# A change to a kernel

A Trainium2 kernel in raw Bass. Each change is traced through the code before it is run; then its result is given, and at the end why.

## The inputs

From the reference program:

~~~python
D_MODEL = 1024
BATCH = 1
SEQ = 512
DEPTH = 1
DEC_BATCH = 8
DEC_SEQ = 16
PAST_LEN = 1024
CHUNK = 64
GM_CHUNK = 128
GM_HEADS = 8
GM_HEAD_DIM = 128
GM_WIDTH = GM_HEADS * GM_HEAD_DIM
SSD_HEADS = 16
SSD_HEAD_DIM = 64
SSD_WIDTH = SSD_HEADS * SSD_HEAD_DIM
SSD_GROUPS = 2
SSD_STATE = 128
CONV_W = 4
CONV_DIM = SSD_WIDTH + 2 * SSD_GROUPS * SSD_STATE
D_MIX = GM_WIDTH + SSD_WIDTH
D_IN_PROJ = 2 * GM_WIDTH + SSD_WIDTH + CONV_DIM + SSD_HEADS
D_FF = 2816
N_MOD = 9
EPS = 1e-6
kernel_name = "hymba_gmlp_ssd_macaron_adaln_stream"
_drawn_inputs = setup_inputs
def setup_inputs(seed: int = 0) -> dict:
    key = jax.random.key(seed)
    ks = jax.random.split(key, 25)
    f32 = jnp.float32
    def nrm(k, shape, s):
        return jax.random.normal(k, shape, f32) * s
    dt0 = jnp.exp(jax.random.uniform(ks[17], (DEPTH, SSD_HEADS), f32, math.log(1e-3), math.log(1e-1)))
    return {
        "x_prompt": nrm(ks[0], (BATCH, SEQ, D_MODEL), 1.0),
        "x_sample": nrm(ks[1], (DEC_BATCH, DEC_SEQ, D_MODEL), 1.0),
        "state_ssm": nrm(ks[2], (DEPTH, DEC_BATCH, SSD_HEADS, SSD_HEAD_DIM, SSD_STATE), 0.1),
        "state_conv": nrm(ks[3], (DEPTH, DEC_BATCH, CONV_W - 1, CONV_DIM), 0.5),
        "c_prompt": nrm(ks[4], (BATCH, D_MODEL), 1.0),
        "c_sample": nrm(ks[5], (DEC_BATCH, D_MODEL), 1.0),
        "w_ada": nrm(ks[6], (DEPTH, D_MODEL, N_MOD * D_MODEL), 0.5 * D_MODEL ** -0.5),
        "b_ada": nrm(ks[7], (DEPTH, N_MOD * D_MODEL), 0.02),
        "norm_g": 1.0 + nrm(ks[8], (DEPTH, 3, D_MODEL), 0.02),
        "ffn_w1": nrm(ks[9], (DEPTH, 2, D_MODEL, 2 * D_FF), D_MODEL ** -0.5),
        "ffn_w2": nrm(ks[10], (DEPTH, 2, D_FF, D_MODEL), D_FF ** -0.5),
        "w_in": nrm(ks[11], (DEPTH, D_MODEL, D_IN_PROJ), D_MODEL ** -0.5),
        "gm_norm_g": 1.0 + nrm(ks[12], (DEPTH, GM_WIDTH), 0.02),
        "gm_ws": nrm(ks[13], (DEPTH, GM_HEADS, GM_CHUNK, GM_CHUNK), GM_CHUNK ** -0.5),
        "gm_b": 1.0 + nrm(ks[14], (DEPTH, GM_HEADS, GM_CHUNK), 0.02),
        "conv_w": nrm(ks[15], (DEPTH, CONV_W, CONV_DIM), CONV_W ** -0.5),
        "conv_b": nrm(ks[16], (DEPTH, CONV_DIM), 0.02),
        "dt_bias": dt0 + jnp.log(-jnp.expm1(-dt0)),
        "a_log": jnp.log(jax.random.uniform(ks[18], (DEPTH, SSD_HEADS), f32, 1.0, 16.0)),
        "d_skip": 1.0 + nrm(ks[19], (DEPTH, SSD_HEADS), 0.1),
        "ssd_norm_g": 1.0 + nrm(ks[20], (DEPTH, SSD_WIDTH), 0.02),
        "w_out": nrm(ks[21], (DEPTH, D_MIX, D_MODEL), D_MIX ** -0.5),
        "final_norm_g": 1.0 + nrm(ks[22], (D_MODEL,), 0.02),
        "w_ada_final": nrm(ks[23], (D_MODEL, 2 * D_MODEL), 0.5 * D_MODEL ** -0.5),
        "b_ada_final": nrm(ks[24], (2 * D_MODEL,), 0.02),
    }
def setup_inputs(seed=0):
    import zlib
    import numpy as np
    out = dict(_drawn_inputs(seed))
    spreads = {}
    factors = {'gm_norm_g': 8.398,
     'gm_b': 46.035,
     'd_skip': 5.295,
     'ssd_norm_g': 32.939,
     'final_norm_g': 2.875,
     'b_ada_final': 2.833}
    for name, (base, spread) in spreads.items():
        noise = np.random.default_rng([zlib.crc32(name.encode()), seed]).standard_normal(out[name].shape)
        drawn = base * np.exp(spread * noise) if base else spread * noise
        out[name] = __import__('jax').numpy.asarray(drawn.astype(out[name].dtype))
    for name, factor in factors.items():
        out[name] = (out[name] * factor).astype(out[name].dtype)
    return out
~~~

## The kernel

This version passes the check below. Parts that the changes do not touch are left out, as marked.

~~~python
from contextlib import ExitStack
import concourse.bass as bass
from concourse import mybir
F32 = mybir.dt.float32
F32R = mybir.dt.float32r
ACT = mybir.ActivationFunctionType
ALU = mybir.AluOpType
AX = mybir.AxisListType
P = 128
D_MODEL = 1024
SEQ = 512
DEC_BATCH = 8
# ... lines 13 to 15 left out
BANK = 512
TT = TOK // P
ST = TT - 1
KD = D_MODEL // P
# ... lines 20 to 72 left out
def trunk_program(nc, x_prompt, x_sample, state_ssm, state_conv, c_prompt, c_sample, w_ada, b_ada, norm_g,
# ... lines 74 to 96 left out
    ident = sb("ident", [P, P])
# ... lines 98 to 100 left out
    after = sb("after", [P, 2, P])
    after_r = sb("after_r", [P, 2, P], F32R)
    stream_of = sb("stream_of", [P, DEC_BATCH])
    rT = sb("rT", [P, TOK])
    ssum = sb("ssum", [P, TOK])
    sq = sb("sq", [P, TOK])
    tmp = [sb(f"tmp{i}", [P, TOK]) for i in range(2)]
# ... lines 108 to 197 left out
    y_row = sb("y_row", [P, TT, D_MODEL], stack=reg)
    reg.close()
    acc = [ps("acc0", 2 * BANK), ps("acc1", 2 * BANK)]
    pB = ps("pB", 2 * BANK)
    pC = ps("pC", 2 * BANK)
# ... lines 203 to 232 left out
    x_ready = sem("x_ready")
    hhi_ready, hid_ready = sem("hhi_ready"), sem("hid_ready")
    sq_ready, sq_added = sem("sq_ready"), sem("sq_added")
    rms_mm, rms_sqrt, rcol_ready, r_tr, rinv_ready = (
        sem("rms_mm"), sem("rms_sqrt"), sem("rcol_ready"), sem("r_tr"), sem("rinv_ready"))
# ... lines 238 to 272 left out
    z_tr, z_rowed, row_done, y_out = sem("z_tr"), sem("z_rowed"), sem("row_done"), sem("y_out")
# ... lines 274 to 293 left out
    SPLIT = 2 * P
    LATE = ST - 1
    LATE_ROWS = [(h, c) for c in (2, 3, ST) for h in range(2)]
    HALF_ROWS = LATE_ROWS + [(h, c) for h in range(2) for c in range(2)]
    banks = [t[:, i * BANK:(i + 1) * BANK] for t in (acc[0], acc[1], pB, pC) for i in range(2)]
    LATE_BANK = (2, 3, 4, 5, 6, 1, 0, 7)
    EARLY_BANK = (4, 5)
    z_bank_out, sum_bank = banks[2], banks[3]
    R_TURNS = 8
# ... lines 303 to 369 left out
        for _ in range(kh):
# ... lines 371 to 474 left out
    ADDED0 = (0, 0, KD - 1, 2 * KD - 1, 3 * KD - 2)
# ... lines 476 to 480 left out
    def _(sp):
# ... lines 482 to 612 left out
        for n, (h, c) in enumerate(HALF_ROWS):
# ... lines 614 to 616 left out
            sp.dma_start(dst, y_row[:, c, cols]).then_inc(y_out, 16)
        sp.wait_ge(y_out, 16 * len(HALF_ROWS))
    @block.gpsimd
    def _(pool):
# ... lines 621 to 625 left out
        st.done(nc.gpsimd.affine_select(out=ident[:, :], in_=ident[:, :], pattern=[[-1, P]],
                                        compare_op=ALU.not_equal, fill=1.0, base=0, channel_multiplier=1))
# ... lines 628 to 642 left out
        def first_product(j):
            f = FIRST_TILE[j]
            st.done(nc.gpsimd.tensor_tensor(out=hn_f(f)[:, SEQ:TOK], in0=xT[:, f * TOK + SEQ:(f + 1) * TOK],
                                            in1=rT[:, SEQ:TOK], op=ALU.mult))
        def norm_samples(m, used0, shift, scale):
# ... lines 648 to 657 left out
            for j in range(KD):
# ... lines 659 to 687 left out
                st.done(nc.gpsimd.tensor_tensor(out=t, in0=t, in1=rT[:, SEQ:TOK], op=ALU.mult))
                to = tv
                if m == 1:
                    to = by_stream(tmp[f % 2][:, SEQ:TOK])
# ... lines 692 to 711 left out
        def v_store(i):
            pool.wait_ge(vn_ready, i + 1)
            pool.dma_start(gm_v_sample[0].rearrange("b t d -> (b t) d")[:, bass.ds(i * P, P)],
                           xadd[:, ST * P:TT * P]).then_inc(v_out, 16)
# ... lines 716 to 722 left out
        def z_samples(f):
            pool.wait_ge(x_ready, 2 * KD + f + 1)
            wait(pool, z_tr, f - 1)
            nc.gpsimd.tensor_tensor(out=by_stream(tmp[f % 2][:, SEQ:TOK]),
# ... lines 727 to 732 left out
    def _(pe):
        mm = nc.tensor.matmul
        def unit(n, i, hi, lo, k_ready, ks=None):
# ... lines 736 to 741 left out
            for k in ks:
                k_ready(k)
                for t, (w, a) in enumerate(((wh, hi), (wh, lo), (wl, hi))):
                    for h in range(2):
                        last = mm(acc[p][:, h * BANK:h * BANK + HALF], w[:, k, :],
# ... lines 747 to 750 left out
        def unit_by_halves(n, i, hi, lo, k_ready):
# ... lines 752 to 755 left out
            for h in range(2):
                for k in range(kt):
                    if h == 0:
                        k_ready(k)
                    for t, (w, a) in enumerate(((wh, hi), (wh, lo), (wl, hi))):
                        last = mm(half(acc[p], h), w[:, k, :], a[:, k * TOK + h * HALF:k * TOK + (h + 1) * HALF],
# ... lines 762 to 765 left out
        def dt_rows(k):
            for t, a in enumerate((hn_hi, hn_lo)):
                for h in range(2):
                    mm(pC[0:2 * QUAD, h * BANK:h * BANK + HALF], dtw[:, k, :],
# ... lines 770 to 781 left out
        def mean_square(m):
            out = pC
            j = LAST_SQUARE.get(m)
            pe.wait_ge(sq_added, ADDED0[m] + KD - (j is not None))
            for c in range(TT):
                last = mm(out[:, c * P:(c + 1) * P], ssum[:, c * P:(c + 1) * P], ones_mean[:, 0:1].broadcast_to([P, P]),
                          start=(c in (0, ST)), stop=(j is None and c >= ST - 1))
            if j is not None:
                for c in range(TT):
# ... lines 791 to 794 left out
                    last = mm(out[:, c * P:(c + 1) * P], sq[:, c * P:(c + 1) * P],
                              ones_mean[:, 0:1].broadcast_to([P, P]), start=False, stop=(c >= ST - 1))
            last.then_inc(rms_mm, 1)
        def spread_r(m):
            pe.wait_ge(rcol_ready, m + 1)
            out = pC if m else acc[0]
            for c in (ST, *range(ST)):
                last = nc.tensor.transpose(out[:, c * P:(c + 1) * P], rcol[:, c:c + 1].broadcast_to([P, P]), ident[:, :])
                if c == ST:
                    last.then_inc(r_tr, 1)
            last.then_inc(r_tr, 1)
        def to_tokens(out, src, used, v):
            wait(pe, used, v)
            for c in range(TT):
                last = nc.tensor.transpose(out[:, c * P:(c + 1) * P], src[:, c * P:(c + 1) * P], ident[:, :])
            return last
        def cond_rows(bank, raw):
            for k in range(KD):
                q = k % (P // QUAD)
                last = mm(ch_rows[bank][q * QUAD:(q + 1) * QUAD, :], c_f32[:, k, :], kxn(raw, KD, ADA_COLS)[:, k, :],
                          start=(k < P // QUAD), stop=(k >= KD - P // QUAD))
            last.then_inc(ch_mm, 1)
        def chunk_cols(i, m, bank, row):
            pe.wait_ge(ch_row, i + (m + 1))
            for f in range(2):
                last = mm(ch_cols[bank][:, f * NSTR:(f + 1) * NSTR], row[:, f * P:(f + 1) * P], quadsum[:, 0:NSTR],
                          start=True, stop=True)
            last.then_inc(ch_tr, 1)
        def first_rows(s):
            wait(pe, ch_row, s - 1)
# ... lines 825 to 832 stand in the diff
            for f in range(KD):
# ... lines 834 to 844 stand in the diff
        mm(pB[:, BANK + P:BANK + P + N_PAR], p_row[0:N_PAR, :], ident[0:N_PAR, 0:N_PAR],
           start=True, stop=True).then_inc(par_tr, 1)
        pe.wait_ge(xt_done, TT)
        spread_r(0)
        pe.wait_ge(c_used, 1)
        first_rows(0)
        pe.wait_ge(quads_done, 2)
        def duo_rows(duo):
            for j in range(2):
# ... lines 854 to 858 left out
            for kk in range(KQ):
                for j in range(2):
                    for kh in range(2):
                        k, q = kh * KQ + kk, 2 * j + kh
                        last = mm(q_rows[lane_of(duo)][q * QUAD:(q + 1) * QUAD, :], c_f32[:, k, :],
                                  kxn(duo_raw(duo, j), KD, ADA_COLS)[:, k, :], start=(kk == 0), stop=(kk == KQ - 1))
            last.then_inc(d_mm, 1)
        def duo_cols(duo):
# ... lines 867 to 870 left out
            for t in range(2):
                last = nc.tensor.transpose(q_cols[lane][:, t * P:(t + 1) * P],
                                           srow[:, lane * ADA_COLS + t * P:lane * ADA_COLS + (t + 1) * P], ident[:, :])
# ... lines 874 to 877 left out
        def keep_clock(n):
            for _ in range(n):
                mm(acc[1][:, 0:2 * P], ident[:, :], upto[:, :, :].rearrange("p a b -> p (a b)"), start=True, stop=True)
        def plain_first(fi):
# ... lines 882 to 884 left out
            for j, k in enumerate(order):
# ... lines 886 to 896 left out
                for d, lo, a in gate_up:
# ... lines 898 to 904 left out
                    for h in range(2):
                        last = mm(half(acc[d], h), w, a[:, k * TOK + h * HALF:k * TOK + (h + 1) * HALF],
# ... lines 907 to 909 left out
        def plain_pair(fi, p):
            b = BLK_PAIR[p]
            for d in range(2):
                for odd in range(2):
# ... lines 914 to 918 left out
                    for kk in range(KQ):
                        k = odd * KQ + kk
                        for t, (w, a) in enumerate(((whi_, hn_hi), (whi_, hn_lo), (wlo_, hn_hi))):
                            for h in range(2):
                                last = mm(half(acc[d], h), w[:, kk * P:(kk + 1) * P],
# ... lines 924 to 926 left out
        def product(fi, b, out, block, first, groups=None):
            pe.wait_ge(blk_lo, fi * NB + b + 1)
            whi_, wlo_ = (slot_of(fi, b, lo, WB) for lo in range(2))
            for kk in range(KQ):
# ... lines 931 to 933 left out
                for t, (w, a) in enumerate(((whi_, a_hi), (whi_, a_lo), (wlo_, a_hi))):
                    last = mm(out, w[:, kk * P:(kk + 1) * P], a, start=(first and kk == 0 and t == 0),
# ... lines 936 to 973 left out
        def first_downs(fi, part):
# ... lines 975 to 977 left out
            for stretch in range(2):
                for d in range(3 if third else 2):
# ... lines 980 to 996 left out
                    for k, t, h in left:
                        last = mm(a[h], w[t // 2][:, k, :],
# ... lines 999 to 1002 left out
        def late_z(f):
            pe.wait_ge(prod_ready, 3 * KD + f + 1)
            pe.wait_ge(tms_ready, 3 * KD + f + 2)
            if f == 0:
                pe.wait_ge(down_used, (2 * len(PARTS) - 1) * KD + LATE_BANK.index(2) + 1)
            wait(pe, z_rowed, f)
            for i in range(LATE):
                last = nc.tensor.transpose(z_bank_out[:, i * P:(i + 1) * P], tmp[f % 2][:, SPLIT + i * P:SPLIT + (i + 1) * P],
                                           ident[:, :])
# ... lines 1012 to 1020 stand in the diff
            for i in range(n):
                mm(sum_bank[:, i * P:(i + 1) * P], ssum[:, (c0 + i) * P:(c0 + i + 1) * P],
                   ones_mean[:, 0:1].broadcast_to([P, P]), start=(i == 0), stop=False)
            pe.wait_ge(sq_ready, squared)
            for i in range(n):
                last = mm(sum_bank[:, i * P:(i + 1) * P], sq[:, (c0 + i) * P:(c0 + i + 1) * P],
                          ones_mean[:, 0:1].broadcast_to([P, P]), start=False, stop=(i == n - 1))
            last.then_inc(rms_mm, 1)
        def shift_row(kind):
            for f in range(KD):
                v = sh_wide[:, f * P:(f + 1) * P] if kind else modc[:, 9 * KD + f, 0:1].broadcast_to([P, P])
                last = nc.tensor.transpose(shift_rows[kind][:, f * P:(f + 1) * P], v, ident[:, :])
            last.then_inc(r_tr, 1)
        def last_downs():
# ... lines 1035 to 1037 left out
            def down_of(d, ks, a, c, n):
                w = [slot_as(1, BLK_DOWN[part] + d, lo) for lo in range(2)]
                for k in ks:
                    for t in range(3):
                        last = mm(a[:, 0:n], w[t // 2][:, k, :], (hid_hi, hid_lo)[t % 2][:, k * TOK + c:k * TOK + c + n],
                                  start=(k == 0 and t == 0), stop=(k == kt - 1 and t == 2))
                return last
            def late(d, ks):
                return down_of(d, ks, banks[LATE_BANK[d]], SPLIT, TOK - SPLIT)
            def early(d):
                if d < 2:
                    pe.wait_ge(down_used, used0 + LATE_BANK.index(EARLY_BANK[d]) + 1)
                else:
                    pe.wait_ge(x_ready, 3 * KD + d - 1)
                down_of(d, range(kt), banks[EARLY_BANK[d % 2]], 0, SPLIT).then_inc(half_done, 1)
            pe.wait_ge(hid_ready, ready + kt - 1)
            pe.wait_ge(down_used, used0)
            pe.wait_ge(d_sum, DUOS)
            for d in range(5):
                pe.wait_ge(blk_lo, b + d + 1)
                late(d, range(kt - 1))
            pe.wait_ge(hid_ready, ready + kt)
            for d in range(5):
                late(d, (kt - 1,)).then_inc(blk_done, 1)
            pe.wait_ge(c_sum, 3 * (wino_before(1, N_PAIR - 1) + 1))
            pe.wait_ge(silu_done, 2 * N_PAIR)
# ... lines 1064 to 1097 stand in the diff
        def down(fi, part, d):
            b, kt, a = BLK_DOWN[part] + d, PARTS[part], down_halves(fi, part, d)
            before = (fi * len(PARTS) + part) * KD
            pe.wait_ge(blk_lo, fi * NB + b + 1)
            if d == 1:
                pe.wait_ge(c_sum, 3 * (wino_before(fi, PART0[part] + kt - 1) + 1))
            else:
                wait(pe, down_used, before + max(d - 1 - int(third_beside(fi, part) and d < 5), 0))
            halves_first = part == len(PARTS) - 1 and d == KD - 1
            w = [slot_as(fi, b, lo) for lo in range(2)]
            ks = [(k, t, h) for k in range(kt) for t in range(3) for h in range(2)]
            if halves_first:
                ks.sort(key=lambda x: x[2])
            for k, t, h in ks:
                if d == 0 and t == 0 and h == 0 and k in (0, kt - 1):
                    pe.wait_ge(hid_ready, fi * N_PAIR + PART0[part] + (kt if k else kt - 1))
                last = mm(a[h], w[t // 2][:, k, :],
# ... lines 1115 to 1148 left out
        def state_columns(js):
            for j in js:
                last = mm(pB[:, BANK + j * 24:BANK + j * 24 + P], st_row[0:24, j * P:(j + 1) * P], ident[0:24, :],
# ... lines 1152 to 1166 left out
        def conv_tr_tile(p, i, j, src=None):
            pe.wait_ge(xcv_ready, i * 2 + (j + 1))
            to_tokens(pB, tmp[p] if src is None else src, conv_tr_used, i * 2 + j).then_inc(conv_tr, 1)
# ... lines 1170 to 1179 left out
        for c in range(TT):
            last = mm(pC[:, c * QUAD:(c + 1) * QUAD], sq[0:2 * QUAD, c * P:(c + 1) * P], quadsum[0:2 * QUAD, :],
# ... lines 1182 to 1194 left out
        for j in range(CT):
            dst = (acc[(U_Z + 1) % 2][0:TAIL, j * P:(j + 1) * P] if j < 8 else pC[0:TAIL, (j - 8) * P:(j - 7) * P])
            last = mm(dst, tails[:, j, :], ident[:, :], start=True, stop=True)
# ... lines 1198 to 1200 left out
        for s in range(TT * SSD_G):
            c, g = divmod(s, SSD_G)
            tok = slice(c * P, (c + 1) * P)
            dst = pB[:, s * P:(s + 1) * P] if c < ST else pC[:, BANK + g * P:BANK + (g + 1) * P]
            last = mm(dst, bcf[:, g, tok], bcf[:, SSD_G + g, tok], start=True, stop=True)
# ... lines 1206 to 1209 left out
        np_ = ST * HEADS
        for q, mask in enumerate((upto, after)):
            mm(pC[:, q * nh:q * nh + np_], mask[:, 0, :], dt_a[:, 0:np_], start=True, stop=True)
            mm(pC[:, q * nh + np_:(q + 1) * nh], mask[:, 1, :], dt_a[:, np_:nh], start=True, stop=True)
        mm(pC[:, 2 * nh:3 * nh], ones[:, :], dt_a[:, :], start=True, stop=True)
        for j in range(HP):
            last = mm(pC[:, 3 * nh + j * DEC_BATCH:3 * nh + (j + 1) * DEC_BATCH],
# ... lines 1217 to 1219 left out
        def seg(s):
# ... lines 1221 to 1223 left out
            for t in range(2):
                for q in range(2):
                    last = mm(pB[:, q * BANK:(q + 1) * BANK], after_r[:, int(s >= ST * SSD_G), :],
                              wd[t][:, 4 * q:4 * q + 4, :].rearrange("p a b -> p (a b)"), start=(t == 0), stop=(t == 1))
            last.then_inc(seg_done, 1)
        LAST_P = ST * SSD_G - 1
        def within(s):
# ... lines 1231 to 1236 left out
            for h in range(HG):
                last = mm(out[:, h * HDIM:(h + 1) * HDIM], gd[:, h, :], xdt[:, h * HDIM:(h + 1) * HDIM],
                          start=True, stop=True)
            last.then_inc(y_mm, 1)
        def carried(s):
            c, g = divmod(s, SSD_G)
            pe.wait_ge(hst_ready, s)
            mm(pC[:, BANK:2 * BANK], bcf[:, SSD_G + g, c * P:(c + 1) * P], hst[:, g * BANK:(g + 1) * BANK],
               start=True, stop=True).then_inc(yo_mm, 1)
        def step_state(s):
# ... lines 1247 to 1251 left out
            mm(pC[:, BANK:2 * BANK], btm[:, c, g * P:(g + 1) * P], xds, start=True, stop=True).then_inc(st_mm, 1)
# ... lines 1253 to 1269 left out
        def state_tr(j):
            pe.wait_ge(h0_in[j % len(h0_ring)], 16 * (j // len(h0_ring) + 1))
            wait(pe, h0T_ready, j)
            for b in range(DEC_BATCH):
                last = nc.tensor.transpose(acc_h0[:, b * P:(b + 1) * P], h0_ring[j % len(h0_ring)][:, b, :], ident[:, :])
            last.then_inc(h0_tr, 1)
        def state_up(j):
# ... lines 1277 to 1284 left out
            for q in range(2):
                t = slice(q * P // 2, (q + 1) * P // 2)
                last = mm(acc_h1[:, q * BANK:(q + 1) * BANK], xds_of[g][t, jj * P:(jj + 1) * P],
                          bblk[g][t, q * BANK:(q + 1) * BANK], start=True, stop=True)
            last.then_inc(h1_mm, 1)
        def state_y(j):
# ... lines 1291 to 1298 left out
            for odd in range(2):
                for q in range(DEC_BATCH // 2):
                    b = 2 * q + odd
                    last = mm(y_bank[g][q * PAIR:(q + 1) * PAIR, BANK + jj * P:BANK + (jj + 1) * P],
# ... lines 1303 to 1307 left out
        pe.wait_ge(hst_ready, ST * SSD_G)
        pe.wait_ge(y_done, ST * SSD_G)
        for j in range(HP):
            last = nc.tensor.transpose(pC[:, j * P:(j + 1) * P], hst[:, j * P:(j + 1) * P], ident[:, :])
        last.then_inc(hout_tr, 1)
        all_evacuated(pe, (U_V + 1) % 2, U_V)
        for _ in range(STATE_KEEP):
            mm(acc_h1[:, 0:2 * P], ident[:, :], upto[:, :, :].rearrange("p a b -> p (a b)"), start=True, stop=True)
# ... lines 1316 to 1333 left out
        def y_tile(k):
# ... lines 1335 to 1337 left out
            dst = (pB, pC)[k % 2]
            wait(pe, yz_ready, k - 1)
            for c in range(TT):
                last = nc.tensor.transpose(dst[:, c * P:(c + 1) * P], ytm3[:, c, k * P:(k + 1) * P], ident[:, :])
            last.then_inc(yt_tr, 1)
        def ws_tile(h):
# ... lines 1344 to 1346 left out
            for dst, src in ((pB, wst), (pC, wsb)):
                last = nc.tensor.transpose(dst[:, h * P:(h + 1) * P], src[:, h, :], ident[:, :])
            if h == 7:
                last.then_inc(ws_tr, 1)
        def mix(h):
            pe.wait_ge(vn_ready, h + 1)
            wait(pe, mix_used, h)
            for c in range(TT):
                last = mm(pC[:, c * P:(c + 1) * P], xadd[:, c * P:(c + 1) * P],
                          wmT[:, int(c == ST), bass.ds(h * P, P)], start=True, stop=True)
            last.then_inc(mix_mm, 1)
        def vu(i):
# ... lines 1359 to 1361 left out
            to_tokens(pB, tmp[0], vc_ready, i).then_inc(vt_tr, 1)
# ... lines 1363 to 1374 left out
        to_tokens(pB, tmp[0], vc_ready, 0).then_inc(vt_tr, 1)
# ... lines 1376 to 1403 left out
    def _(act):
        st = Steps(act, act_step)
        A = nc.scalar.activation
        def hi(n, i=0):
# ... lines 1408 to 1415 left out
            A(weights(n, i, 0, w), wraw[p][:, 0:w], ACT.Copy).then_inc(whi_done, 1)
        def done(n, i=0):
            act.wait_ge(unit_done, i * 2 + (n + 1))
        def blk(fi, b):
# ... lines 1420 to 1432 left out
            A(slot_as(fi, b, 0), source_of(fi, b), ACT.Copy).then_inc(blk_hi, 1)
        def rms_root(m):
            act.wait_ge(rms_mm, m)
            A(rcol[:, :], pC[:, 0:TOK].rearrange("p (c x) -> p c x", x=P)[:, :, 0], ACT.Sqrt, bias=eps_t[:, 0:1]
              ).then_inc(rms_sqrt, 1)
        def copy_r(m):
            src = pC if m else acc[0]
            act.wait_ge(r_tr, 2 * m + 1)
            A(rT[:, SEQ:TOK], src[:, SEQ:TOK], ACT.Copy).then_inc(rs_ready, 1)
            act.wait_ge(r_tr, 2 * m + 2)
            A(rT[:, 0:SEQ], src[:, 0:SEQ], ACT.Copy).then_inc(rinv_ready, 1)
        def sqrt_table():
            A(warm[:, :], eps_t[:, :], ACT.Sqrt)
        def late_prompt(f):
            wait(act, z_tr, f - 1)
            A(tmp[f % 2][:, SPLIT:SEQ], xT[:, f * TOK + SPLIT:f * TOK + SEQ], ACT.Copy, scale=modc[:, 10 * KD + f, 0:1]
              ).then_inc(prod_ready, 1)
        def late_row(f):
            act.wait_ge(z_tr, f + 1)
            A(y_row[:, 2:TT, f * P:(f + 1) * P], z_bank_out[:, 0:LATE * P].rearrange("p (c n) -> p c n", c=LATE), ACT.Copy
              ).then_inc(z_rowed, 1)
        def late_square(d):
            wait(act, sq_added, ADDED0[4] + d - 1)
            act.wait_ge(x_ready, 2 * KD + d + 1)
            A((rT, sq)[d % 2][:, SPLIT:TOK], xT[:, d * TOK + SPLIT:(d + 1) * TOK], ACT.Square).then_inc(sq_ready, 1)
        def early_prompt(f):
            if f >= 2:
                act.wait_ge(z_tr, KD + f - 1)
            A(tmp[f % 2][:, 0:SPLIT], xT[:, f * TOK:f * TOK + SPLIT], ACT.Copy, scale=modc[:, 10 * KD + f, 0:1]
# ... lines 1462 to 1468 stand in the diff
            if d >= 2:
                act.wait_ge(sq_added, ADDED0[4] + KD - 2 + d)
            A((rT, sq)[d % 2][:, 0:SPLIT], xT[:, d * TOK:d * TOK + SPLIT], ACT.Square).then_inc(sq_ready, 1)
        def token_root(n, c0, m):
            act.wait_ge(rms_mm, m)
            A(rcol[:, c0:c0 + n], sum_bank[:, 0:n * P].rearrange("p (c x) -> p c x", x=P)[:, :, 0], ACT.Sqrt,
              bias=eps_t[:, 0:1]).then_inc(rms_sqrt, 1)
        def last_downs():
            blk(1, NB - 1)
            act.wait_ge(mod_ready, 6)
            for d in range(KD):
                late_square(d)
# ... lines 1481 to 1491 stand in the diff
                early_square(d)
                early_row(d - 2)
                early_prompt(d)
            early_row(6)
            token_root(2, 0, 5)
            early_row(7)
        def last_square(m, ready):
            act.wait_ge(xhalf_ready, LAST_SQUARE[m] + 1)
            A(half_of(sq, 0), half_of(tile(xT, KD - 1), 0), ACT.Square).then_inc(sqhalf_ready, 1)
            act.wait_ge(x_ready, ready)
            A(half_of(sq, 1), half_of(tile(xT, KD - 1), 1), ACT.Square).then_inc(sq_ready, 1)
        def norm(m, hn0, shift):
            for f in range(KD):
                b = modc[:, shift + f, 0:1]
                act.wait_ge(prod_ready, prod0[0] + f + 1)
                act.wait_ge(tms_ready, tms0[0] + f + 1)
                A(tile(hn_hi, f), tmp[f % 2][:, :], ACT.Identity, bias=b).then_inc(nhi_ready, 1)
# ... lines 1509 to 1517 left out
        def high(fi, order, j):
            act.wait_ge(hnf_ready, fi * KD + j + 1)
            act.wait_ge(tms_ready, tms0[0] + j + 1)
            A(tile(hn_hi, order[j]), hn_f(order[j]), ACT.Copy).then_inc(nhi_ready, 1)
        def norm_first():
            def row(s):
                act.wait_ge(ch_mm, s + 1)
                wait(act, ch_tr, s - 1)
                A(ada_row[s % 2][:, :], ch_rows[s % 2], ACT.Copy).then_inc(ch_row, 1)
# ... lines 1527 to 1573 left out
        A(warm[:, :], ident[:, 0:1], ACT.Silu)
# ... lines 1575 to 1582 left out
        A(rcol[:, :], rcol[:, :], ACT.Sqrt, bias=eps_t[:, 0:1], scale=1.0 / D_MODEL).then_inc(rms_sqrt, 1)
        act.wait_ge(c_tr, 1)
        c_cols = pB[:, 0:KD * NSTR].rearrange("p (k c) -> p k c", c=NSTR)
        A(c_f32[:, :, 0:NSTR], c_cols, ACT.Copy).then_inc(c_used, 1)
        copy_r(0)
        def duo_row(duo):
# ... lines 1589 to 1592 left out
            A(srow[:, lane * ADA_COLS:(lane + 1) * ADA_COLS], q_rows[lane], ACT.Copy).then_inc(d_row, 1)
        def t_high(fi, kk):
            act.wait_ge(t_sum, 3 * (KQ * fi + kk + 1))
            A(t_part(0, kk, 0, 1), t2_f(kk), ACT.Copy)
            A(t_part(0, kk, 1, 3), t34_f(kk)[:, :], ACT.Copy).then_inc(thi_ready, 1)
        def t1_high(fi):
            act.wait_ge(blk_done, fi * NB + BLK_PAIR[PLAIN])
            for q in range(2):
                A(hn_hi[:, 2 * q * TOK:2 * (q + 1) * TOK].rearrange("p (k x) -> p k x", k=2)[:, :, HALF:TOK],
                  t1_two(q), ACT.Copy).then_inc(thi_ready, 1)
        def hid_high(fi, p):
            act.wait_ge(hidp_done, fi * N_PAIR + p + 1)
            A(tile(hid_hi, p - PART0[PART_OF[p]]), hidp[:, :], ACT.Copy).then_inc(hhi_ready, 1)
        def plain_pair(fi, p):
            b = BLK_PAIR[p]
            act.wait_ge(blk_done, fi * NB + b + 2)
            A(split2(silg[:, :]), halves(acc[0]), ACT.Silu).then_inc(silu_done, 1)
# ... lines 1610 to 1624 left out
        def wino_pair(fi, p):
            b, n = BLK_PAIR[p], wino_before(fi, p)
            x = x_bank[p % 2]
            def snapshot(name, bank, done):
                act.wait_ge(blk_done, fi * NB + b + done)
                A(snaps[name], bank, ACT.Copy).then_inc(snap, 1)
# ... lines 1631 to 1677 left out
        def ffn(fi, squares):
            last_part = len(PARTS) - 1
            for part, kh in enumerate(PARTS):
# ... lines 1681 to 1695 left out
                for d in range(KD):
# ... lines 1697 to 1705 left out
                    act.wait_ge(x_ready, x0[0] + d + 1)
                    A(sq[:, :], tile(xT, d), ACT.Square).then_inc(sq_ready, 1)
# ... lines 1708 to 1720 left out
        A(stT[:, :, :], pB[:, BANK:BANK + CT * 24].rearrange("p (j r) -> p j r", r=24), ACT.Copy).then_inc(st_done, 1)
        done(U_X)
        A(split2(sq[0:2 * QUAD, :]), halves(pC)[0:2 * QUAD], ACT.Copy).then_inc(dt_rowed, 1)
# ... lines 1724 to 1728 left out
        def xbc_in(n, i, j):
# ... lines 1730 to 1735 left out
            A(by_stream(xpad[b][:, PAD_P:PAD], PAD_S)[:, :, 3:PAD_S],
              by_stream(acc[p][:, BANK + SEQ - HALF:BANK + HALF]), ACT.Copy).then_inc(acc_free[p], 1)
# ... lines 1738 to 1748 left out
        def conv_out(i, j):
# ... lines 1750 to 1754 left out
            A(dst, pB[:, 0:TOK].rearrange("p (c n) -> p c n", c=TT), ACT.Copy).then_inc(conv_tr_used, 1)
# ... lines 1756 to 1776 left out
        A(dt_zr[:, :], dt_a[:, :], ACT.Copy).then_inc(dta_hi, 1)
# ... lines 1778 to 1788 left out
        A(tail_row[:, 2 * BANK:CONV_DIM], pC[0:TAIL, 0:CONV_DIM - 2 * BANK], ACT.Copy).then_inc(tail_done, 1)
# ... lines 1790 to 1798 left out
        def make_bblk(g):
            act.wait_ge(*((seg_done, TT * SSD_G) if g else (st_mm, ST * SSD_G)))
# ... lines 1801 to 1804 left out
        def state_copy(j):
            act.wait_ge(h0_tr, j + 1)
            wait(act, ys_mm, j - 1)
            A(h0Ts[j % 2].rearrange("p a b n -> p a (b n)"),
              acc_h0[:, :].rearrange("p (a x) -> p a x", a=SSD_G), ACT.Copy).then_inc(h0T_ready, 1)
        def silu_z(j):
            n = U_Z + j
            done(n)
            A(split2(tile(zs, j)), halves(acc[n % 2]), ACT.Silu).then_inc(acc_free[n % 2], 1)
# ... lines 1814 to 1830 left out
        for q in range(2):
            A(hout[q], pC[:, q * BANK:(q + 1) * BANK], ACT.Copy).then_inc(hout_ready, 1)
# ... lines 1833 to 1842 left out
        def v_stats(h):
            act.wait_ge(vc_ready, h + 1)
            A(sq[:, :], tmp[1][:, :], ACT.Square).then_inc(vsq_ready, 1)
            act.wait_ge(vvar_ready, h + 1)
            A(stat[:, 3, :], stat[:, 2, :], ACT.Sqrt, bias=eps_t[:, 0:1], scale=1.0 / P).then_inc(vstd_ready, 1)
        def gm_hi_part(h):
            act.wait_ge(gmp_ready, h + 1)
            A(tile(gm_hi, h), gmp[:, :], ACT.Copy).then_inc(gmhi_ready, 1)
        def y_square(j):
            act.wait_ge(sq_added, j + ADDED0[2])
            A(rT[:, :].rearrange("p (c n) -> p c n", c=TT), ytm3[:, :, bass.ds(j * P, P)], ACT.Square
              ).then_inc(sq_ready, 1)
        def vu(i):
# ... lines 1856 to 1866 left out
            A(split2(tmp[0][:, :]), halves(acc[U_V % 2]), ACT.Gelu_apprx_tanh).then_inc(acc_free[U_V % 2], 1)
# ... lines 1868 to 1874 left out
            A(split2(gu[:, :]), halves(acc[(U_V + 1) % 2]), ACT.Gelu_apprx_tanh).then_inc(acc_free[(U_V + 1) % 2], 1)
# ... lines 1876 to 1885 left out
        for f in range(KD):
            act.wait_ge(yp_ready, f + 1)
            A(tile(hn_hi, f), tmp[f % 2][:, :], ACT.Copy).then_inc(yhi_ready, 1)
# ... lines 1889 to 1892 left out
        for f in range(KD):
            if f:
                hi(U_OY + f + 1)
            wait(act, sq_added, ADDED0[3] + f)
# ... lines 1897 to 1901 left out
            act.wait_ge(x_ready, x0[0] + f + 1)
            A(sq[:, :], tile(xT, f), ACT.Square).then_inc(sq_ready, 1)
# ... lines 1904 to 1913 left out
    def _(dve):
# ... lines 1915 to 1925 left out
        def add_gated(n, i, f, q, count_x):
# ... lines 1927 to 1934 left out
            if count_x:
                ins.then_inc(x_ready, 1)
# ... lines 1937 to 1948 left out
        def add_gated_by_halves(m, a, q, finished, used, after_first_half):
# ... lines 1950 to 1957 left out
            add_samples(x).then_inc(x_ready, 1)
# ... lines 1959 to 2005 left out
        def r_of(m):
            dve.wait_ge(rms_sqrt, m + 1)
# ... lines 2008 to 2084 left out
        for c in range(TT):
            dve.wait_ge(xt_tr, c + 1)
            V.tensor_copy(xT[:, :].rearrange("p (f t) -> p f t", t=TOK)[:, :, c * P:(c + 1) * P],
                          acc[c % 2][:, :].rearrange("p (f t) -> p f t", t=P)).then_inc(xt_done, 1)
# ... lines 2089 to 2158 left out
        def gated_pair(fi, p):
            dve.wait_ge(blk_done, fi * NB + BLK_PAIR[p] + 4)
            dve.wait_ge(silu_done, fi * N_PAIR + p + 1)
            V.tensor_tensor(out=split2(hidp[:, :]), in0=split2(silg[:, :]), in1=halves(acc[1]), op=ALU.mult
# ... lines 2163 to 2236 left out
        def down(fi, part, d, q, between):
# ... lines 2238 to 2240 left out
            if last:
                wait(dve, x_ready, 2 * KD * fi + d)
# ... lines 2243 to 2252 left out
            if last:
                ins.then_inc(x_ready, 1)
            else:
                st.done(ins)
        def part_square(k, square, a, b, added):
            dve.wait_ge(sq_ready, k + 1)
            dve.wait_ge(sq_added, ADDED0[4] + added)
            V.tensor_tensor(out=ssum[:, a:b], in0=ssum[:, a:b], in1=square[:, a:b], op=ALU.add).then_inc(sq_added, 1)
        def rows(c, a, b):
            return V.scalar_tensor_tensor(out=y_row[:, c, a:b], in0=y_row[:, c, a:b], scalar=rcol[:, c:c + 1],
                                          in1=shift_rows[int(c == ST)][:, a:b], op0=ALU.mult, op1=ALU.add)
# ... lines 2264 to 2266 left out
        def token_r(c0, n, m):
            dve.wait_ge(rms_sqrt, m)
            V.reciprocal(out=rcol[:, c0:c0 + n], in_=rcol[:, c0:c0 + n]).then_inc(rcol_ready, 1)
            dve.wait_ge(rcol_ready, m)
        def last_downs(q):
            part = len(PARTS) - 1
            b, used0 = NB + BLK_DOWN[part], (2 * len(PARTS) - 1) * KD
            for d in range(KD):
                a, x = banks[LATE_BANK[d]], tile(xT, d)
                n = SEQ - SPLIT
                dve.wait_ge(x_ready, 2 * KD + d)
# ... lines 2278 to 2280 left out
                V.scalar_tensor_tensor(out=x[:, SPLIT:SEQ], in0=a[:, 0:n], scalar=gate[:, q, d * GRP:d * GRP + 1],
                                       in1=x[:, SPLIT:SEQ], op0=ALU.mult, op1=ALU.add).then_inc(down_used, 1)
                dve.wait_ge(down_used, used0 + d + 1)
                add_samples(x).then_inc(x_ready, 1)
                if d == 0:
                    blk(1, NB - 1)
                if d:
                    part_square(3 * KD + d - 1, (rT, sq)[(d - 1) % 2], SPLIT, TOK, d - 1)
            for d in range(KD):
                a, x = banks[EARLY_BANK[d % 2]], tile(xT, d)
                dve.wait_ge(x_ready, 3 * KD + d)
# ... lines 2292 to 2305 stand in the diff
            dve.wait_ge(z_rowed, 2 * KD)
            rows_of(HALF_ROWS[8:10])
        def ffn(fi, q, sq0):
            cols = None
            for part, kh in enumerate(PARTS):
                for p in range(PART0[part], PART0[part] + kh):
                    if p < PLAIN:
                        plain_pair(fi, p)
                    else:
                        wino_pair(fi, p, cols)
# ... lines 2316 to 2330 left out
                for d in range(KD):
                    down(fi, part, d, q, lambda: add_square(sq0 + KD - 2 - fi, sq))
# ... lines 2333 to 2399 left out
        for j in range(XT_, CT):
            if j == DT_AT:
                dve.wait_ge(dt_tr, 1)
                V.tensor_tensor(out=by_tile(dt_z),
                                in0=pC[:, 0:TT * QUAD].rearrange("p (c h) -> p c h", h=QUAD)[:, :, 16:32],
# ... lines 2405 to 2424 left out
        def make_xdt(s):
# ... lines 2426 to 2428 left out
            V.tensor_tensor(out=heads(xds_of[int(s > ST * SSD_G)]), in0=heads(xdt), in1=wide(expo[:, 1, h0:h0 + HG]), op=ALU.mult)
# ... lines 2430 to 2441 left out
        def add_before(s):
            c, g, h0, x = parts(s)
            V.tensor_tensor(out=heads(yt1), in0=heads(y_bank[int(s > ST * SSD_G)][:, BANK:2 * BANK]), in1=wide(expo[:, 0, h0:h0 + HG]),
# ... lines 2445 to 2447 left out
        def add_within(s):
            c, g, h0, x = parts(s)
            dve.wait_ge(y_mm, s + 1)
            V.tensor_tensor(out=x, in0=yt2, in1=y_bank[int(s > ST * SSD_G)][:, 0:BANK], op=ALU.add).then_inc(y_done, 1)
        V.tensor_copy(gd[:, :, :].rearrange("p a (b x) -> p (a b) x", x=HDIM),
                      dt_a[:, ST * HEADS:TT * HEADS].unsqueeze(2).broadcast_to([P, HEADS, HDIM])
# ... lines 2454 to 2458 left out
        n_p = ST * SSD_G
        for a, b, src in ((0, n_p, pB[:, :]), (n_p, TT * SSD_G, pC[:, BANK:BANK + SSD_G * P])):
# ... lines 2461 to 2464 left out
        for s in range(ST * SSD_G):
# ... lines 2466 to 2479 left out
            if s + 1 == ST * SSD_G:
# ... lines 2481 to 2485 left out
            if c:
                V.tensor_tensor(out=hs, in0=hs, in1=pC[:, BANK:2 * BANK], op=ALU.add).then_inc(hst_ready, 1)
            else:
                V.tensor_copy(hs, pC[:, BANK:2 * BANK]).then_inc(hst_ready, 1)
# ... lines 2490 to 2675 left out
~~~

## The check

Each version is built for the chip and then run in the instruction-level simulator with its race detector on. The run must end, and the outputs must be finite and agree with the reference within bounds. A version can fail by a data race, a semaphore race, a deadlock, NaN or inf, wrong values, a read of memory that it has not written, or a refusal by the build. The simulator fills memory that was never written with NaN and refuses most reads of bytes that still belong to an earlier tile.

## Change 1, to the kernel above

~~~diff
--- before.py
+++ after.py
@@ -825,8 +825,10 @@
             pe.wait_ge(ada_in[FIRST_RAW[s]], 16 * (1 + FIRST_RAW[:s].count(FIRST_RAW[s])))
             cond_rows(s % 2, ada_raw[FIRST_RAW[s]])
         pe.wait_ge(pool_step, 2)
-        for _ in range(6):
-            mm(acc[1][:, 0:P], ident[:, :], ident[:, :], start=True, stop=True)
+        def fill(n):
+            for _ in range(n):
+                mm(pC[:, 0:P], ident[:, :], ident[:, :], start=True, stop=True)
+        fill(6)
         for c in range(TT):
             pe.wait_ge(x_in[c], 16)
             wait(pe, xt_done, c - 1)
@@ -834,11 +836,14 @@
                 last = nc.tensor.transpose(acc[c % 2][:, f * P:(f + 1) * P], x_row[c][:, f * P:(f + 1) * P],
                                            ident[:, :])
             last.then_inc(xt_tr, 1)
+            if c < ST:
+                fill(3)
         pe.wait_ge(c_silu, 1)
         for k in range(KD):
             last = mm(pB[:, k * NSTR:(k + 1) * NSTR], c_sil[0:NSTR, k * P:(k + 1) * P], ident[0:NSTR, 0:NSTR],
                       start=True, stop=True)
         last.then_inc(c_tr, 1)
+        fill(4)
         pe.wait_ge(masks_done, 1)
         pe.wait_ge(setup_in, 16 * 7)
         mm(pB[:, BANK:BANK + MODT], b_row[0:MODT, :], ident[0:MODT, 0:MODT], start=True, stop=True)
@@ -1012,9 +1017,10 @@
             last.then_inc(z_tr, 1)
         def early_z(f):
             pe.wait_ge(prod_ready, 4 * KD + f + 1)
-            pe.wait_ge(z_rowed, KD + f)
+            pe.wait_ge(z_rowed, KD + max(f - 1, 0))
             for i in range(2):
-                last = nc.tensor.transpose(z_bank_out[:, i * P:(i + 1) * P], tmp[f % 2][:, i * P:(i + 1) * P], ident[:, :])
+                c = (f % 2) * SPLIT + i * P
+                last = nc.tensor.transpose(z_bank_out[:, c:c + P], tmp[f % 2][:, i * P:(i + 1) * P], ident[:, :])
             last.then_inc(z_tr, 1)
         def token_sums(c0, n, added, squared):
             pe.wait_ge(sq_added, added)
@@ -1064,34 +1070,33 @@
             for d in range(5, KD):
                 pe.wait_ge(blk_lo, b + d + 1)
                 late(d, range(kt)).then_inc(blk_done, 1)
-                for f in ((0,), (1, 2), (3,))[d - 5]:
-                    late_z(f)
+                late_z(d - 5)
             early(0)
+            late_z(3)
+            early(1)
             late_z(4)
-            early(1)
-            late_z(5)
-            late_z(6)
             pe.wait_ge(mod_ready, 6)
             pe.wait_ge(down_used, used0 + LATE_BANK.index(0) + 1)
             shift_row(0)
+            late_z(5)
+            early(2)
+            late_z(6)
+            early(3)
             late_z(7)
-            early(2)
             pe.wait_ge(down_used, used0 + 4)
             token_sums(2, LATE, ADDED0[4] + KD - 1, 4 * KD)
+            early_z(0)
+            early(4)
+            early_z(1)
             pe.wait_ge(down_used, used0 + KD)
             shift_row(1)
-            early(3)
-            early(4)
-            early_z(0)
-            early_z(1)
             early(5)
             early_z(2)
             early(6)
             early_z(3)
-            early_z(4)
             early(7)
-            early_z(5)
-            early_z(6)
+            for f in range(4, KD - 1):
+                early_z(f)
             pe.wait_ge(rms_sqrt, 5)
             token_sums(0, 2, ADDED0[4] + 2 * (KD - 1), 5 * KD)
             early_z(7)
@@ -1462,7 +1467,7 @@
               ).then_inc(prod_ready, 1)
         def early_row(f):
             act.wait_ge(z_tr, KD + f + 1)
-            A(y_row[:, 0:2, f * P:(f + 1) * P], z_bank_out[:, 0:SPLIT].rearrange("p (c n) -> p c n", c=2), ACT.Copy
+            A(y_row[:, 0:2, f * P:(f + 1) * P], z_bank_out[:, (f % 2) * SPLIT:(f % 2 + 1) * SPLIT].rearrange("p (c n) -> p c n", c=2), ACT.Copy
               ).then_inc(z_rowed, 1)
         def early_square(d):
             act.wait_ge(x_ready, 3 * KD + d + 1)
@@ -1481,11 +1486,11 @@
                 if d >= 2:
                     late_row(d - 2)
                 late_prompt(d)
+            early_square(0)
+            early_square(1)
             late_row(6)
-            early_square(0)
             early_prompt(0)
             late_row(7)
-            early_square(1)
             early_prompt(1)
             token_root(LATE, 2, 4)
             for d in range(2, KD):
@@ -2292,14 +2297,17 @@
                 dve.wait_ge(half_done, len(LAST_SQUARE) + d + 1)
                 V.scalar_tensor_tensor(out=x[:, 0:SPLIT], in0=a[:, 0:SPLIT], scalar=gate[:, q, d * GRP:d * GRP + 1],
                                        in1=x[:, 0:SPLIT], op0=ALU.mult, op1=ALU.add).then_inc(x_ready, 1)
-                if d:
-                    part_square(4 * KD + d - 1, (rT, sq)[(d - 1) % 2], 0, SPLIT, KD - 2 + d)
+                if d >= 2:
+                    part_square(4 * KD + d - 2, (rT, sq)[d % 2], 0, SPLIT, KD - 3 + d)
                 if d == 3:
                     token_r(2, LATE, 5)
+                    dve.wait_ge(r_tr, R_TURNS + 1)
+                    dve.wait_ge(z_rowed, KD)
+                if d == 5:
                     dve.wait_ge(r_tr, R_TURNS + 2)
-                    dve.wait_ge(z_rowed, KD)
                 if 3 <= d < 6:
                     rows_of(LATE_ROWS[2 * (d - 3):2 * (d - 2)])
+            part_square(5 * KD - 2, (rT, sq)[0], 0, SPLIT, 2 * KD - 3)
             token_r(0, 2, 6)
             dve.wait_ge(z_rowed, KD + KD // 2)
             rows_of(HALF_ROWS[6:8])
~~~

### Trace

1. The diff in order.
- PE setup: six warm-up matmuls move from `acc[1][:, 0:P]` to `pC[:, 0:P]` through `fill(n)`. `fill(3)` follows x tiles 0 to 3, and `fill(4)` follows `c_tr`.
- `early_z`: the wait drops from `z_rowed >= KD + f` to `KD + max(f - 1, 0)`, and the destination alternates between columns 0:256 and 256:512 of `z_bank_out`.
- PE tail: `late_z`, `early`, `early_z`, `shift_row` and `token_sums` are reordered.
- `early_row`: reads the half chosen by `f % 2`.
- ACT: `early_square(0)` and `early_square(1)` move ahead of `late_row(6)`.
- DVE: early squares are added two trips late instead of one, a final `part_square` is added, and the `r_tr` wait is split between d == 3 and d == 5.

2. Do the fills read or overwrite anything live? They come after `pool_step >= 2`, the same wait that guarded the old six, and read only `ident`. They write bank 6 (`pC` columns 0:128). DVE's x copies read `acc[c % 2]`, `c_tr` lands in `pB`, and `spread_r(0)` uses `acc[0]`. `first_rows(0)`, the first `cond_rows`, is called later on the same PE queue. No printed reader of `pC` overlaps the fills, so nothing is found here.

3. Early squares against DVE. `early_square(0)` fills `rT[:, 0:256]` and raises `sq_ready` to 33; `early_square(1)` fills `sq[:, 0:256]` and raises it to 34. Relative to `ADDED0[4]`, `sq_added` stands at 7 after the late adds.
- d=2: `part_square(32, rT, ..., 7)` waits for `sq_ready` 33 and takes the sum to 8. `early_square(2)` waits for exactly 8 before reusing `rT`.
- d=5: k=35 needs `sq_ready` 36, which is square 3 in `sq`. It waits for 10 and makes 11, and `early_square(5)` waits for 11.
- d=7: k=37 needs 38, square 5, waits for 12 and makes 13. `early_square(7)` waits for 13.
- After the loop: k=38 needs 39, square 6 in `rT`, and makes 14.
`token_sums(0, 2, ADDED0[4] + 14, 40)` then adds `ssum` and square 7 from `sq`. All eight squares are counted once. The late sum reads columns 256:640, disjoint from the early squares' 0:256.

4. Can the new order cycle? ACT reaches `early_square(0)` after `late_row(5)`, which needs `z_tr` 6. PE gets through `late_z(5)` using `late_prompt(5)` and `z_rowed` 5. It has already issued `early(0)` and `early(1)`, whose waits are `down_used` used0+3 and used0+4. DVE therefore finishes early trips 0 and 1, giving `x_ready` 25 and 26, and these release both early squares and PE's `early(2)` and `early(3)`. `late_row(6)` then gives `z_rowed` 7 for `late_z(7)`. The first `token_sums` precedes `early(4)`. DVE trip 3 needs `rms_sqrt` 5, which comes from `token_root(LATE, 2, 4)`, ahead of ACT's d=2. That closes.

5. The later trips. DVE d=3 and d=4 use tiles c=2 and c=3, hence `shift_rows[0]` only, covered by `r_tr` R_TURNS+1. d=5 uses c=4 and waits for R_TURNS+2. PE issues `shift_row(1)` before `early(5)`, so DVE's trip 5 can be served. `early_z(6)` needs `z_rowed` 13, made by `early_row(4)` in ACT's d=6, before `early_prompt(6)`. The final `early_z(7)` needs 14, made by `early_row(5)`. No cycle appears.

6. Does alternating halves protect the bytes of `z_bank_out`? `early_z(0)` writes 0:256 after all eight late rows. `early_z(1)` writes 256:512. `early_z(2)` returns to 0:256 after `z_rowed >= 9`, so `early_row(0)` has read it. The middle trip f=4 waits for 11, which is row 2; f=7 waits for 14, which is row 5. `tmp` is guarded too: `early_prompt(f)` waits for `z_tr >= KD + f - 1`. Byte overlap is excluded.

7. Is the bank excluded as well? `banks[2]` is `acc[1][:, 0:BANK]`, 512 fp32 columns or 2048 bytes, so both halves lie in one PSUM bank and all four quadrants. The Trainium skill, "PSUM — Partial Sum Buffer", says a TensorE write and a ScalarE access in the same bank and quadrant collide even at disjoint columns, and that the guard must be by bank.

8. Follow the first pair. ACT's `early_row(0)` waits for `z_tr >= 9` and reads columns 0:256. PE's `early_z(1)` waits for `prod_ready >= 34` and `z_rowed >= 8`, then writes 256:512. `early_prompt(1)`, which supplies 34, stands before `early_row(0)` on ACT. Does the intervening `early(4)` order them? It waits for `x_ready >= 27`, DVE trip 2, which does not wait for `early_row(0)`. In the other direction, `early_row(0)` needs `z_tr` 9, from `early_z(0)`, not 10. Neither waits for the other.

9. Later pairs repeat it. `early_z(2)` waits for `z_rowed` 9, leaving `early_row(1)`, which raises it to 10, free to read the same bank. `early_z(5)` waits for 12 while `early_row(4)` makes 13. The removed `KD + f` was what separated each PE write from the preceding ACT read.

10. Weighing: counts, values and progress hold on the printed lines. The fault is the unordered PE write and ACT read of bank 2, beginning with `early_z(1)` against `early_row(0)`, open on every trip from f=1. The forecast is a race report for a PSUM bank conflict. What remains uncertain is whether the detector judges by bank or only by bytes.

Verdict before the run: it fails with a data race (chance of passing: 17 in 100).

### Result

The version failed with a data race.

~~~text
PsumBankConflict: PSUM bank conflict (core 0): Activation READ(acc1) and the earlier PE WRITE(acc1) both use PSUM bank 2, partitions 0-31, and nothing orders them: the earlier instruction is PE instruction #9452 and engine Activation is only synchronized with PE instructions through #9441.
Prior Instruction I-10550 :  PE Matmult out=[dt.float32@acc1_set+384:[[1024, 128], [1, 128]]] in=[dt.float32@ident_set:[[128, 128], [1, 128]], dt.float32@tmp1_set+128:[[640, 128], [1, 128]]] start_tensor_calc=True stop_tensor_calc=True is_transpose=True tile_size=(128, 128) tile_position=(0, 0)  update:S[z_tr]++1
Current Instruction I-13314 : ACT Activation wait:S[z_tr]>=9 out=[dt.float32@y_row_set:[[5120, 128], [1024, 2], [1, 128]]] in=[dt.float32@acc1_set:[[1024, 128], [1, 256]], 0, 1, 0] func=ActivationFunctionType.Copy  update:S[z_rowed]++1
~~~

## Trying a fix

Step 8 found this. The PE write at acc1+384 from tmp1+128 is `early_z(1)` with i = 1; the Activation READ waiting for `z_tr` >= 9 is `early_row(0)`. PE #9452 lies beyond the synchronized #9441. Each `early_z(f)` must again wait for the preceding row copy.

~~~diff
--- before.py
+++ after.py
@@ -1018,5 +1018,5 @@
         def early_z(f):
             pe.wait_ge(prod_ready, 4 * KD + f + 1)
-            pe.wait_ge(z_rowed, KD + max(f - 1, 0))
+            pe.wait_ge(z_rowed, KD + f)
             for i in range(2):
                 c = (f % 2) * SPLIT + i * P
~~~

`KD + f` puts `early_row(f - 1)` before every transpose of `early_z(f)`, which separates the bank. The risk is a cycle in the new order. `early_z(1)` needs row 0, released by DVE trip 2. `early_z(6)` needs row 5, hence `x_ready` 32 from `early(7)`, already issued. `early_z(7)` needs row 6, which waits only for `early_z(6)`. No cycle appears; a hidden fault on left-out lines remains possible. Chance of passing: 89 in 100.

The patched version passed the check.

The run confirms that `KD + f` removes the report and that the new order with it neither races nor stalls in the simulator; the patched version was not run on a chip. The patch cures every trip. It gives up the overlap of row f - 1 with `early_z(f)`, so the alternating halves of bank 2, still in place, no longer let any two accesses run together.

## Why change 1 failed

The deciding rule is in the Trainium skill's PSUM page: TensorE and ScalarE accesses to one bank and quadrant must be ordered, even at disjoint columns. Before the change, `pe.wait_ge(z_rowed, KD + f)` made PE wait until ACT had read the previous tile.

On a chip the result could be wrong: the skill page reports `PSUM_COLLISION` and wrong read data for overlapping accesses at disjoint columns. This kernel on a chip: not run.

The trace in hindsight. The forecast was right. Steps 7 and 8 decided it.

Step 6's "`early_prompt(f)` waits for `z_tr >= KD + f - 1`" is false for f = 0 and 1: the code says `if f >= 2`. Those two trips need no such wait against the late transposes: they write columns 0:256 of `tmp`, and `late_z` reads only from column 256 on.

The message settles step 10's doubt whether the detector judges by bank. The later pairs of step 9 follow from the printed waits, though the message names only the first. Step 2 rests partly on left-out lines for the users of `pC`. The patched version's pass agrees with steps 4 and 5 that the order can finish, now with the stricter wait.

To carry over. When a change splits one PSUM buffer into halves to loosen a PE-to-ACT wait, work out each half's bank and quadrants and, where the halves share both, check that every PE write is ordered with the other half's reader. If the halves move to separate banks, check the previous users of the added bank as well.
